# A change to a kernel

A Trainium2 kernel in raw Bass. Each change is traced through the code before it is run; then its result is given, and at the end why.

## The inputs

From the reference program:

~~~python
D_MODEL = 1024
BATCH = 1
SEQ = 512
DEPTH = 1
D_MIX = D_MODEL
D_REC = D_MIX // 2
D_ATT = D_MIX - D_REC
N_LRU_BLOCKS = 8
LRU_BLOCK = D_REC // N_LRU_BLOCKS
LRU_C = 8.0
CONV_WIDTH = 4
HEAD_DIM = 64
N_HEADS = D_ATT // HEAD_DIM
DILATED_PATTERNS = ((128, 1), (512, 4), (2048, 16))
ROPE_THETA = 10000.0
NORM_EPS = 1e-6
NEG_INF = -1e30
D_IN_PROJ = 2 * D_REC + 4 * D_ATT
SPLIT_IDX = (D_REC, 2 * D_REC, 2 * D_REC + D_ATT, 2 * D_REC + 2 * D_ATT, 2 * D_REC + 3 * D_ATT)
GRID_W = 64
CTX_LEN = 256
N_BRANCH = 3
BRANCH_WIDTH = D_MODEL // 2
POOL_WINDOWS = (2, 4, 8, 16)
POOL_GROUPS = len(POOL_WINDOWS)
POOL_GROUP_DIM = BRANCH_WIDTH // POOL_GROUPS
DIFF_HEAD_DIM = 64
DIFF_HEADS = BRANCH_WIDTH // (2 * DIFF_HEAD_DIM)
DIFF_V_DIM = 2 * DIFF_HEAD_DIM
DIFF_QK_WIDTH = DIFF_HEADS * 2 * DIFF_HEAD_DIM
DIFF_V_WIDTH = DIFF_HEADS * DIFF_V_DIM
ROPE_AXIS_FREQS = DIFF_HEAD_DIM // 4
Q_BLOCK = 128
RWKV_HEAD = 64
RWKV_HEADS = BRANCH_WIDTH // RWKV_HEAD
DECAY_LORA = 64
def setup_inputs(seed=0):
    out = dict(first_inputs(seed))
    for name, value in second_inputs(seed + 1).items():
        if name != "x":
            out[name + "_2"] = value
    return out
def setup_inputs(seed=0):
    import zlib
    import numpy as np
    out = dict(_drawn_inputs(seed))
    spreads = {}
    factors = {'conv_b': 3.531,
     'b_rg_a': 8.0,
     'b_rg_x': 8.0,
     'norm1_g_2': 4.24,
     'norm2_g_2': 3.234,
     'pool_scale_2': 3.405,
     'q_norm_g_2': 8.0,
     'k_norm_g_2': 8.0,
     'lambda_qk_2': 4.548,
     'subln_g_2': 27.596,
     'decay_w2_2': 6.55,
     'aaa_a0_2': 2.711,
     'aaa_a2_2': 3.628,
     'k_k_2': 22.417,
     'k_a_2': 3.399,
     'gn_w_2': 43.028,
     'gn_b_2': 64.0}
    for name, (base, spread) in spreads.items():
        noise = np.random.default_rng([zlib.crc32(name.encode()), seed]).standard_normal(out[name].shape)
        drawn = base * np.exp(spread * noise) if base else spread * noise
        out[name] = jnp.asarray(drawn.astype(out[name].dtype))
    for name, factor in factors.items():
        out[name] = (out[name] * factor).astype(out[name].dtype)
    return out
~~~

## The kernel

This version passes the check below. Parts that the changes do not touch are left out, as marked.

~~~python
import math
from contextlib import ExitStack
import numpy as np
import concourse.bass as bass
from concourse import mybir
F = mybir.dt.float32
I32 = mybir.dt.int32
U32 = mybir.dt.uint32
ALU = mybir.AluOpType
ACT = mybir.ActivationFunctionType
AX = mybir.AxisListType.X
D = 1024
S = 512
# ... lines 14 to 21 left out
NCOL = 57024
# ... lines 23 to 50 left out
ROPES, NROPE = offsets(ROPE_SPEC)
LNC_OFF = [0, 128, 384, 768]
LNC_N = 1280
# ... lines 54 to 61 left out
    def up(self, *name):
        self.n += 16
        self.at[name] = self.n
        return self.sem, 16
    def __getitem__(self, name):
        return self.sem, self.at.get(name if isinstance(name, tuple) else (name,), 0)
class Line:
# ... lines 69 to 73 left out
    def wait_ge(self, *tokens):
        for sem, value in tokens:
            if value > self.seen.get(id(sem), 0):
                self.seen[id(sem)] = value
                self.e.wait_ge(sem, value)
    def then_inc(self, *name):
        if not self.chain:
            self.ins.then_inc(self.sem, 1)
            self.n += 1
        assert self.dry or self.at[name] == self.n, name
        assert not self.dry or name not in self.at, name
        self.at[name] = self.n
        return self
    def mark(self, *name):
        self.at[name] = self.n
    def last(self):
        return self.sem, self.n
# ... lines 91 to 102 left out
    def dma(self, out, in_, signal, by_element=False):
        if by_element:
            self.e.dma_start(out, in_, allow_slow_non_contiguous=True).then_inc(*signal)
        else:
            self.e.dma_start(out, in_).then_inc(*signal)
# ... lines 108 to 114 left out
    def tt(self, out, a, b, op):
        self.begins()
        return self.ends(self.e.tensor_tensor(out, a, b, op))
# ... lines 118 to 122 left out
    def stt(self, out, a, s, b, op0, op1):
        self.begins()
        return self.ends(self.e.scalar_tensor_tensor(out=out, in0=a, scalar=s, in1=b, op0=op0, op1=op1))
# ... lines 126 to 152 left out
    def act(self, out, a, func, **kw):
        self.begins()
        return self.ends(self.e.activation(out, a, func, **kw))
    def mm(self, out, lhs, rhs, start, stop):
        return self.ends(self.e.matmul(out, lhs, rhs, start=start, stop=stop))
# ... lines 158 to 165 left out
    def take(self, ring, *name):
        i = self.turn.get(ring, 0)
        self.turn[ring] = i + 1
        banks = ring[i % len(ring)]
        banks = banks if isinstance(banks, tuple) else (banks,)
        tokens = [t for b in banks if self.who[b] is not None for t in self.freed.get(self.who[b], ())]
        for b in banks:
            self.who[b] = name
        if len(banks) == 1:
            self.place[name] = self.tile[:, banks[0], :]
        else:
            self.place[name] = self.tile[:, banks[0]:banks[-1] + 1, :].rearrange("p a b -> p (a b)")
        return tokens
    def __getitem__(self, name):
        return self.place[name if isinstance(name, tuple) else (name,)]
    def free(self, token, *name):
        self.freed[name] = (token,)
# ... lines 183 to 194 left out
class Arena:
    def __init__(self, tile, n, top=0):
        self.t, self.n, self.top = tile, n, top
    def get(self, w, dt=None, **dims):
        a = self.t[:, self.top:self.top + w]
        self.top += w
        assert self.top <= self.n, (self.top, self.n)
        if dt is not None:
            a = a.bitcast(dt)
        if dims:
            names = " ".join(dims)
            a = a.rearrange(f"p ({names}) -> p {names}", **dims)
        return a
def bc(ap, n):
    return ap.unsqueeze(2).broadcast_to([128, ap.shape[1], n])
# ... lines 210 to 222 stand in the diff
XBANK = (7,)
FBANK = (0, 1)
class Stream:
# ... lines 226 to 228 left out
        self.before = {c: order[n - len(bufs)] for n, c in enumerate(order) if n >= len(bufs)}
# ... lines 230 to 233 left out
    def landed(self, c):
        return self.count(c)["w", c]
# ... lines 236 to 238 left out
p1.00 p1.10 gate gate gate gate gate g1.00 gate g2.00 gate gate gate g1.10 gv.000 x1.00 a.000 kn0.00 g2.10 gate gate gv.100 u1.00 a.100 x1.10 kn0.10
kn1.00 u1.10 x2.00 gate p1.01 kn1.10 x2.10 gate p1.11 u2.00 gate x3.00 gate u3.00 gate x4.00 gate u2.10 u4.00 gate x5.00 gate x3.10 u5.00 gate gate
# ... lines 241 to 278 left out
def build(nc, T_):
# ... lines 280 to 283 left out
    xd = internal("xd", (128, 4096))
# ... lines 285 to 294 left out
    with ctx:
        A_ = ctx.enter_context(nc.sbuf_tensor("arena", [128, NCOL], F))
        PSUM = ctx.enter_context(nc.psum_tensor("psum", [128, 8, 512], F))
        def sem(n):
            return ctx.enter_context(nc.semaphore(n))
        T, V, A, G, Y = Line(sem("s_pe"), False), Line(sem("s_dve"), True), Line(sem("s_act"), True), \
            Line(sem("s_pool"), True), Line(sem("s_sp"), False)
        ps = Psum(PSUM)
        counts = []
        def dma(name):
            counts.append(Count(sem("d_" + name)))
            return counts[-1]
        d_par, d_cst, d_x, d_bias, d_lnc, d_pos, d_wbd, d_na = [
            dma(n) for n in ("par", "cst", "x", "bias", "lnc", "pos", "wbd", "na")]
        d_mod = [dma(f"mod{i}") for i in range(5)]
        d_g1, d_n1, d_n3, d_tb, d_xd, d_br, d_rw, d_gn = [
            dma(n) for n in ("g1", "n1", "n3", "tb", "xd", "br", "rw", "gn")]
# ... lines 312 to 314 left out
        d_rope, d_pw = dma("rope"), dma("pw")
        d_half = {(NP - 1, q): dma(f"half{q}") for q in (2, 3, 4, 5)}
        d_xg, d_yo = [dma("xg0"), dma("xg1")], [dma("yo0"), dma("yo1")]
        d_xgo, d_yoo = [dma("xgo0"), dma("xgo1")], [dma("yoo0"), dma("yoo1")]
# ... lines 319 to 325 stand in the diff
        cst, par, eps = ar.get(NCONST), ar.get(NPARAM), ar.get(4)
        cs, lamc, iov, iovn = ar.get(256, k=8, v=32), ar.get(1), ar.get(16, I32), ar.get(1, I32)
        C = {n: cst[:, a:b] for n, (a, b) in CONSTS.items()}
        P = {n: par[:, a:b] for n, (a, b) in COLS.items()}
        ident, ones = C["ident"], C["ones"]
        mark0 = ar.top
        X, HT = ar.get(4096, t=4, d=1024), ar.get(4096, k=8, s=512)
        base = ar.top
# ... lines 334 to 341 left out
        half_in = [r0[:, 2048 * i:2048 * i + 2048].rearrange("p (k n) -> p k n", k=4) for i in range(2)]
        sums_v = [bsum[:, 512 * i:512 * i + 512] for i in range(3)] + [sq1[:, 512 * i:512 * i + 512] for i in range(2)]
        piece_in = [A_[:, NCOL - 4096 + 1024 * i:NCOL - 3072 + 1024 * i].rearrange("p (k n) -> p k n", k=2) for i in range(2)]
        sums_g = [A_[:, NCOL - 2048 + 512 * i:NCOL - 1536 + 512 * i] for i in range(4)]
        dead = Arena(A_, 0, ar.top)
        GA, QT, KT = [ar.get(2048, m=4, s=512) for _ in range(3)]
        VN, GB = [ar.get(2048, t=4, s=512) for _ in range(2)]
# ... lines 349 to 354 stand in the diff
        lw = [lws[:, 4 * i:4 * i + 4] for i in range(8)]
        wbd, Sb3, Pb3, sqj = ar.get(1024), ar.get(512), ar.get(512), ar.get(512)
        sl = [r0[:, 512 * i:512 * (i + 1)] for i in range(8)]
# ... lines 358 to 364 left out
        ar.top = base + 2048
        small = ar.get(64)
        mark2 = ar.top
        TB = ar.get(NROPE)
        RP = {n: TB[:, a:b] for n, (a, b) in ROPES.items()}
        PW, lqb, SUB = ar.get(512, g=4, d=128), ar.get(256), ar.get(512)
        mark3 = ar.top
# ... lines 372 to 382 left out
        ar.top = mark2
# ... lines 384 to 394 left out
        ar.top = mark4
# ... lines 396 to 404 left out
        class Rec:
            def __init__(self, d):
# ... lines 407 to 409 left out
                gb, gk = [g_(1024, h=8, n=128) for _ in range(2)]
# ... lines 411 to 434 left out
        c4 = lambda n: slice(128 * n, 128 * n + 128)
# ... lines 436 to 439 left out
        ar.top = b01_top
# ... lines 441 to 444 left out
        ar.top = mark2 + 10240
# ... lines 446 to 468 left out
        ar.top = mark2 + 4096
        ht3 = [ar.get(1024) for _ in range(2)]
        tt_ = [ar.get(512) for _ in range(2)]
        ar.top = mark2 + 8192
# ... lines 473 to 475 left out
        ar.top = keep
# ... lines 477 to 486 left out
        ar.top = mark2 + 7168
# ... lines 488 to 498 left out
        wk = lambda c: W.buf(c).rearrange("p (k n) -> p k n", k=8)
        wq = lambda c: W.buf(c).rearrange("p (k n) -> p k n", k=4)
        q4 = lambda b: b.rearrange("p (q s) -> p q s", q=4)
        def load(c):
            if c in W.before:
                Y.wait_ge(T["w", W.before[c]])
# ... lines 505 to 509 left out
        def modulation_row(j):
            T.wait_ge(V["cs"], W.landed(j), *ps.take(ALL8, "mr", j))
# ... lines 512 to 517 left out
        def turn8(name, n, h, ring):
            for half in range(2):
                T.wait_ge(*ps.take(ring, name, n, half))
# ... lines 521 to 523 left out
                T.then_inc(name, n, half)
# ... lines 525 to 550 left out
        def pre_scalar():
# ... lines 552 to 558 left out
            A.act(sg, par[:, 0:24], ACT.Sigmoid).then_inc("cs_sg")
# ... lines 560 to 563 left out
            A.act(small1[:, 12:16], small1[:, 0:4], ACT.Sqrt, bias=eps[:, 0:1], scale=1.0 / D).then_inc("sq1")
# ... lines 565 to 577 left out
        def pre_vector():
# ... lines 579 to 593 left out
            for i in range(4):
                V.ts(ht1[i], X[:, i, :], small1[:, 24 + i:25 + i], None, ALU.mult).then_inc("n1", i)
            for i in range(4):
                turn8_dve("f1", i, HT, i)
# ... lines 598 to 600 left out
            for j in (2, 3):
                columns(j)
                o = mods[:, 4 * j:4 * j + 4]
                V.stt(o, o, 1.0, P["npre"][:, 4 * j - 8:4 * j - 4], ALU.add, ALU.mult).then_inc("gmod", j)
# ... lines 605 to 611 stand in the diff
            half_load(0)
            half_load(1)
            load(9)
            load(10)
            half_load(2)
            half_load(3)
# ... lines 618 to 623 stand in the diff
            G.dma(wbd, T_["w_rg"], d_wbd.up("wbd"))
            G.wait_ge(A["ht", 3])
            G.dma(LNC, T_["lnc"], d_lnc.up("lnc"))
        def proj1_tensor():
# ... lines 628 to 632 left out
            for t, (c, m) in enumerate(PROJ1):
                T.wait_ge(W.landed(c), *ps.take(ALL8, "p1", c, m))
                w, b = wk(c), ps["p1", c, m]
                for k in range(8):
                    if t == 0 and k % 4 == 0:
                        T.wait_ge(A["ht", 2 + k // 4], V["ht", 2 + k // 4])
                    if c < 10:
                        T.mm(b, w[:, k, c4(m)], HT[:, k, :], k == 0, k == 7)
                    else:
                        T.mm(b, HT[:, k, c4(m)], w[:, k, :], k == 0, k == 7)
                T.then_inc("p1", c, m)
# ... lines 644 to 648 left out
                    ada_tensor(ADA_SUMS["p1", t], ALL8)
            late.drain()
        def proj1_scalar():
            for t, (c, m) in enumerate(PROJ1):
# ... lines 653 to 658 left out
                b = ps["p1", c, m]
                if c not in (8, 9):
                    A.wait_ge(T["p1", c, m])
                if c == 6:
                    A.act(XA[:, m, 4:516], b, ACT.Copy).then_inc("xa", m)
                    ps.free(A.last(), "p1", c, m)
                elif c == 7:
                    A.act(GA[:, m, :], b, ACT.Sigmoid).then_inc("ga", m)
                elif c == 10:
# ... lines 668 to 675 stand in the diff
                o, raw, tmp = (QT if c == 8 else KT)[:, m, :], tm[m % 2], tm[2]
                b = ps["p1", c, m]
                V.wait_ge(T["p1", c, m])
                V.cp(raw, b).then_inc("raw1", c, m)
                ps.free(V.last(), "p1", c, m)
# ... lines 681 to 685 left out
                V.tt(o, o, tmp, ALU.add).then_inc("rope1", c, m)
# ... lines 687 to 697 left out
            for c in (c1, c2, c3):
                V.stt(ang, rk, -c, ang, ALU.mult, ALU.add)
# ... lines 700 to 702 left out
            V.ts(ru, ru, -1.0, math.pi / 2, ALU.mult, ALU.add).then_inc("ang")
            late = Late()
            for t, (c, m) in enumerate(PROJ1):
# ... lines 706 to 741 stand in the diff
            else:
                Y.wait_ge(T["mc", 3])
            Y.dma(half_in[n % 2].rearrange("p k n -> p (k n)"), T_["w"][ada_chunk(4 + n // 2), :, 2048 * (n % 2):2048 * (n % 2) + 2048],
# ... lines 745 to 757 stand in the diff
            if k % 4 == 3:
                V.then_inc("half", n // 4)
# ... lines 760 to 785 stand in the diff
                    T.mm(ps["ada", j][32 * t:32 * t + 32, 0:128], one_column(v), ada_sum(j, v)[:, c4(t)],
                         v == ADA_VECTORS[j][0], v == last)
            T.then_inc("ada", j)
        def ada_vector(j):
            p = ADA.index(j)
            V.wait_ge(T["ada", j])
            if p > 4:
                V.wait_ge(d_mod[p % 5]["mod", ADA[p - 5]])
            V.cp(arow[p % 5], ps["ada", j][:, 0:128]).then_inc("ada", j)
            ps.free(V.last(), "ada", j)
        def ada_gpsimd(j):
            p = ADA.index(j)
            G.wait_ge(V["ada", j], d_bias["mods2"])
            for v in ADA_VECTORS[j]:
                dst = mods1[j * 512:(j + 1) * 512] if j < 6 else mods2[v - 1, (j - 6) * 512:(j - 5) * 512]
                G.add(dst.rearrange("(t n) -> t n", t=4), arow[p % 5][v:128:32, :], d_mod[p % 5].up("mod", j))
        def mods_stored(j):
            p = ADA.index(j)
            return [d_mod[i % 5]["mod", ADA[i]] for i in range(max(0, p - 4), p + 1)]
        def lru_gpsimd():
# ... lines 806 to 824 stand in the diff
            m = t - 1
            if 0 <= m < 4:
                for j in range(2):
                    T.wait_ge(V["xc", m], d_wbd["wbd"], *ps.take(ALL8, "gate", m, j))
                    T.mm(ps["gate", m, j], wbd[:, c4(4 * j + m)], XC[:, m, :], True, True).then_inc("gate", m, j)
# ... lines 830 to 835 left out
        def lru_scalar(t):
            m = t - 1
            if 0 <= m < 4:
                r_, i_, a_, s_ = lru_sets[m]
                for j, (bn, dst) in enumerate((("b_a", r_), ("b_x", i_))):
                    A.wait_ge(T["gate", m, j])
                    A.act(dst, ps["gate", m, j], ACT.Sigmoid, bias=P[bn][:, m:m + 1])
# ... lines 843 to 845 left out
                A.act(s_, r_, ACT.Tanh, scale=lw[6][:, m:m + 1]).then_inc("th", m)
# ... lines 847 to 855 left out
            if t == 10:
                A.wait_ge(T["rs"])
                A.act(norm, ps["rs"], ACT.Sqrt, bias=eps[:, 0:1], scale=1.0 / 512).then_inc("rsr")
# ... lines 859 to 873 left out
        def lru_vector(t):
# ... lines 875 to 883 left out
            if 0 <= m < 4:
# ... lines 885 to 888 left out
                V.stt(s_, s_, 2.0, r_, ALU.mult, ALU.mult).then_inc("ms", m)
                V.tt(i_, i_, XC[:, m, :], ALU.mult)
            m = t - 4
            if 0 <= m < 4:
# ... lines 893 to 896 left out
                V.tt(XC[:, m, :], r_, GA[:, m, :], ALU.mult).then_inc("ya", m)
            if t == 11:
                V.wait_ge(A["rsr"])
                V.rec(norm, norm)
                for m in range(4):
                    V.stt(XC[:, m, :], XC[:, m, :], P["norm_rec"][:, m:m + 1], norm, ALU.mult, ALU.mult)
                V.then_inc("yan")
        IT1 = [(i, h) for i in range(4) for h in range(8)]
        def att_tensor():
            def scores(x):
                i, h = IT1[x]
# ... lines 908 to 913 stand in the diff
                if x + 1 < len(IT1):
                    scores(x + 1)
                if 0 <= x - 2 < len(IT1):
                    i, h = IT1[x - 2]
                    T.wait_ge(A["p1", x - 2], *ps.take(ABANK, "pt1", x - 2))
# ... lines 919 to 926 stand in the diff
                    i, h = IT1[x - 3]
                    if h == 0:
                        T.wait_ge(*ps.take(OBANK, "o1", i))
# ... lines 930 to 933 left out
                    T.then_inc("pv1", x - 3)
        def att_gated_tensor(i):
            T.wait_ge(V["yb", i], *ps.take(ABANK if i < 3 else YTBANK, "yt", i))
# ... lines 937 to 939 left out
        def att_scalar():
            for x in range(len(IT1) + 3):
                if x < len(IT1):
# ... lines 943 to 948 left out
                    A.act(Pb[x % 3][:, 0:n], Sb[x % 3][:, 0:n], ACT.Exp, bias=st1[:, 56 + x % 3:57 + x % 3],
                          accum_out=st1[:, a:a + 1]).then_inc("p1", x)
                if 0 <= x - 2 < len(IT1):
                    n = 128 * (IT1[x - 2][0] + 1)
                    A.wait_ge(T["pt1", x - 2])
                    if x > 3:
# ... lines 955 to 960 stand in the diff
                    A.act(sqj, YB[i % 2], ACT.Square, accum_out=st1[:, 40 + i:41 + i])
                if x in (12, 20, 28, 34):
                    i = (x - 12) // 8 if x < 34 else 3
                    A.act(st1[:, 44 + i:45 + i], st1[:, 40 + i:41 + i], ACT.Sqrt, bias=eps[:, 0:1],
                          scale=1.0 / 512).then_inc("yr", i)
        def att_gated_vector(i):
            V.wait_ge(T["yt", i])
            V.cp(YBT[:, :, c4(i)], q4(ps["yt", i])).then_inc("ybt", i)
            ps.free(V.last(), "yt", i)
        def att_vector():
            V.wait_ge(d_lnc["lnc"], d_na["na"])
            for x in range(len(IT1) + 3):
                if ("att", x - 1) in ADA_SUMS:
                    ada_vector(ADA_SUMS["att", x - 1])
                if x < len(IT1):
# ... lines 976 to 978 left out
                    if x > 2:
                        V.wait_ge(A["p1", x - 3])
# ... lines 981 to 986 stand in the diff
                    i = IT1[x - 3][0]
                    ri, y, b = st1[:, 24 + 8 * (i % 2):32 + 8 * (i % 2)], YB[i % 2], ps["o1", i]
                    V.wait_ge(A["p1", x - 3])
                    V.rec(ri, st1[:, 8 + 8 * (i % 2):16 + 8 * (i % 2)])
                    V.wait_ge(T["pv1", x - 3])
                    if i > 1:
# ... lines 993 to 1000 stand in the diff
                    V.wait_ge(A["yr", i])
                    V.rec(st1[:, 48 + i:49 + i], st1[:, 44 + i:45 + i])
                    V.stt(y, y, st1[:, 48 + i:49 + i], nbb, ALU.mult, ALU.mult).then_inc("yb", i)
        NORMS = [0, 1, 4, 2, 5, 3]
        TURNS = {1: [0], 2: [4, 1], 3: [5, 2]}
        def out1_sync():
# ... lines 1007 to 1022 stand in the diff
                for hf in range(2):
                    if (i, hf) == (1, 1):
                        att_gated_tensor(3)
                    T.wait_ge(W.landed(12 + hf), V["ybt", i], *ps.take(ALL8, "mix", i, hf))
                    w, b = wk(12 + hf), ps["mix", i, hf]
# ... lines 1028 to 1032 left out
                if ("out1", i) in ADA_SUMS:
                    ada_tensor(ADA_SUMS["out1", i], ALL8)
                for n in TURNS.get(i, ()):
                    T.wait_ge(V["h2", n])
                    turn8("f2", n, ht2[NORMS.index(n) % 2], ALL8)
            T.wait_ge(W.landed(26), A["f2", 2, 0], V["f2", 2, 1], *ps.take(ALL8, "p2", "pool", 0))
            for k in range(8):
                T.mm(ps["p2", "pool", 0][:, 0:384], wk(26)[:, k, c4(0)], HT[:, k, 0:384], k == 0, k == 7)
# ... lines 1041 to 1045 left out
        def out1_scalar():
            def rms(x, n):
                A.act(sq2, x, ACT.Square, accum_out=nst[:, n:n + 1])
                A.act(nst[:, 16 + n:17 + n], nst[:, n:n + 1], ACT.Sqrt, bias=eps[:, 0:1], scale=1.0 / D).then_inc("nst", n)
            A.wait_ge(T["pv1", 31], V["yb", 3])
# ... lines 1051 to 1067 left out
        def out1_vector():
# ... lines 1069 to 1078 left out
            for i in range(4):
# ... lines 1080 to 1090 left out
                V.tt(X[:, i, :], X[:, i, :], mx, ALU.add).then_inc("x1", i)
# ... lines 1092 to 1095 left out
                normed(X[:, i, :], i, gs1, sh1)
                if i in (1, 2):
                    normed(CX[:, i - 1, :], 3 + i, gsc, shc)
                if ("out1", i) in ADA_SUMS:
                    ada_vector(ADA_SUMS["out1", i])
            turn8_dve("f2", 3, HT, 3)
            V.mark("end1")
        end1 = lambda: (T["end1"], V["end1"], A["end1"])
# ... lines 1104 to 1106 left out
        before = {b: a for a, b in zip([("start", 0)] + TILES2, TILES2)}
# ... lines 1108 to 1110 left out
                 "kc": lambda m: tmd[2 * (m % 2)][:, 0:256]}
        wide = lambda n: 256 if n == "kc" else 512
        def proj2_sync():
# ... lines 1114 to 1125 stand in the diff
        def proj2_tensor():
            def pooled(m):
                yield
                T.wait_ge(V["pool", m], d_pw["pw"], *ps.take(ALL8, "pw", m))
                T.mm(ps["pw", m], PW[:, m, :], pt[(m + 1) % 2][:, 0:512], True, True).then_inc("pw", m)
# ... lines 1131 to 1141 left out
            for n, m in TILES2:
                c = CHUNK2[n]
                if (n, m) != ("pool", 0):
                    T.wait_ge(W.landed(c), *ps.take(ALL8, "p2", n, m))
# ... lines 1146 to 1161 left out
        def proj2_scalar():
            def normed(n, m):
# ... lines 1164 to 1172 left out
                A.act(sq_of[n](m), ps["bs", n, m][:, 0:w], ACT.Sqrt, bias=eps[:, 0:1], scale=1.0 / 64).then_inc("rt", n, m)
                ps.free(A.last(), "bs", n, m)
            late = Late()
            A.wait_ge(*end1())
            for n, m in TILES2:
                if n == "pool":
# ... lines 1179 to 1182 left out
                    if m == 3:
                        A.wait_ge(V["lq"])
                        A.act(small[:, 42:44], small[:, 40:42], ACT.Exp).then_inc("lq")
# ... lines 1186 to 1194 left out
        def proj2_vector():
            def pooled(m):
                w, u = 2 << m, PP[:, m, :]
                V.wait_ge(A["pool", m])
                if m:
                    V.wait_ge(T["pw", m - 1])
# ... lines 1201 to 1207 left out
                V.wait_ge(d_rope["rope"])
# ... lines 1209 to 1211 left out
                V.wait_ge(T["pw", m])
                V.ts(B0[:, m, :], ps["pw", m], P["pscale"][:, m:m + 1], None, ALU.mult).then_inc("b0", m)
                ps.free(V.last(), "pw", m)
            def normed(n, m):
# ... lines 1216 to 1219 left out
                V.stt(raw, ps["p2", n, m][:, 0:w], P["qn" if n == "q" else "kn"], sq, ALU.mult, ALU.mult).then_inc("nrm", n, m)
# ... lines 1221 to 1231 left out
            V.wait_ge(*end1())
            V.zero(PP).then_inc("pz")
            for n, m in TILES2:
# ... lines 1235 to 1240 left out
                if (n, m) == ("pool", 3):
                    V.ts(P["qn"], P["qn"], 0.125, None, ALU.mult)
                    V.wait_ge(d_tb["sub"])
# ... lines 1244 to 1246 left out
                    V.red(small[:, 41:42], lqb[:, 128:192], ALU.add).then_inc("lq")
                    V.wait_ge(A["lq"])
# ... lines 1249 to 1259 left out
        def diff_tensor():
# ... lines 1261 to 1265 left out
            def entry(fi, ks):
                if ks[0] == 0:
                    T.wait_ge(W.landed(30), *ps.take(FBANK, "p3", fi))
# ... lines 1269 to 1301 left out
        def diff_scalar():
            A.wait_ge(T["end2"], V["end2"], d_br["b0"])
            for x in range(NX + 4):
# ... lines 1305 to 1335 left out
                if 0 <= x - 4 < NX and IT2[x - 4][1] == 3:
# ... lines 1337 to 1340 left out
                    A.act(st2[:, 36:40], st2[:, 52:56], ACT.Sqrt, scale=1.0 / 128).then_inc("yd", i)
            A.mark("end3")
        def diff_vector():
# ... lines 1344 to 1347 left out
            for x in range(NX + 5):
# ... lines 1349 to 1355 left out
                if 0 <= x - 1 < NX:
# ... lines 1357 to 1361 left out
                    V.stt(p[0], p[1], rc, p[0], ALU.mult, ALU.subtract).then_inc("mix2", x - 1)
                if 0 <= x - 4 < NX and IT2[x - 4][1] == 3:
# ... lines 1364 to 1367 left out
                    V.stt(st2[:, 52:56], s4, 128.0 * EPS, st2[:, 32:36], ALU.mult, ALU.add).then_inc("yv", i)
                if 0 <= x - 5 < NX and IT2[x - 5][1] == 3:
# ... lines 1370 to 1375 left out
                    V.stt(y, y, -LAM1, SUB, ALU.mult, ALU.mult).then_inc("yd", i)
# ... lines 1377 to 1390 left out
        def proj3_sync():
            for c in (30, 31, 32, 33):
                load(c)
            Y.wait_ge(*mods_stored(17))
# ... lines 1395 to 1398 left out
        def proj3_gpsimd():
            G.wait_ge(*end3(), *mods_stored(17))
            for dst, n in ((W2, "decay_w2"), (A2, "aaa_a2"), (G2, "gate_w2"), (MK, "masks")):
                G.dma(dst, T_[n], d_rw.up(n))
        def proj3_tensor():
# ... lines 1404 to 1418 left out
            for c, m, fi in TILES3:
                T.wait_ge(W.landed(c))
# ... lines 1421 to 1551 left out
        half = lambda a, lv: a.rearrange("p h (b two m) -> p h b two m", two=2, m=1 << lv)
# ... lines 1553 to 1570 left out
        def finish_tensor(c, ring, n):
# ... lines 1572 to 1574 left out
            T.wait_ge(*ps.take(ring, "fg", c))
# ... lines 1576 to 1578 left out
            T.wait_ge(V["fy", c], *ps.take(ring, "ft", c))
# ... lines 1580 to 1583 left out
        def finish_scalar(c, st, n):
# ... lines 1585 to 1587 left out
            A.act(st[:, 16:24], st[:, 8:16], ACT.Sqrt, bias=eps[:, 1:2], scale=1.0 / 64).then_inc("fr", c)
# ... lines 1589 to 1622 left out
        def rec_tensor(step, d, n, h_, fin):
            B, c = recs[d], recs[d].order[n]
            GB, GK, AR, KNB, TT, ring = B.GB[n % 2], B.GK[n % 2], B.AR[n % 2], B.KNB[n % 2], B.TT[n % 2], B.ring
            if step == "p1":
                for k in range(2):
                    T.wait_ge(*ps.take(ring, "wa", d, n, k))
# ... lines 1629 to 1633 left out
            elif step in ("g1", "g2"):
# ... lines 1635 to 1637 left out
                for q in range(2):
                    T.wait_ge(*ps.take(ring, "g", d, n, nm, q))
# ... lines 1640 to 1646 left out
            elif step in ("kn0", "kn1"):
                j = int(step[2])
                T.wait_ge(V["kb%d" % j, d, n], *ps.take(ring, "kn", d, n, j))
# ... lines 1650 to 1652 left out
            elif step == "co":
                if lat(d, n):
                    T.wait_ge(V["e2", d, n], *ps.take(ring, "co", d, n))
# ... lines 1656 to 1658 left out
            elif step[0] == "x":
                lv = int(step[1])
                T.wait_ge(V["ti", d, n, lv - 1], *ps.take(ring, "lx", d, n, lv))
# ... lines 1662 to 1835 left out
        def rec_vector(step, d, n, h_, fin):
            B, c = recs[d], recs[d].order[n]
            GB, GK, AR, TT = B.GB[n % 2], B.GK[n % 2], B.AR[n % 2], B.TT[n % 2]
# ... lines 1839 to 2040 left out
        def route_tensor():
# ... lines 2042 to 2076 left out
            def first(i):
                T.wait_ge(V["p0", i])
                for half in range(2):
                    if i == 0:
                        T.wait_ge(*ps.take(SIX, "tn", 0, half))
                    for q in range(4):
                        T.mm(ps["tn", 0, half][:, c4(q)], X[:, i, c4(4 * half + q)], P0[:, i, :], (i, q) == (0, 0), (i, q) == (3, 3))
                    if i == 3:
                        T.then_inc("tn", 0, half)
# ... lines 2086 to 2130 left out
        def route_scalar():
            ss = small
            def turned(i, half):
                A.wait_ge(T["f4", i, half])
                A.act(HT[:, 4 * half:4 * half + 4, c4(i)], q4(ps["f4", i, half]), ACT.Copy).then_inc("f4", i, half)
# ... lines 2136 to 2150 left out
            for i in range(4):
# ... lines 2152 to 2161 left out
                A.act(ht3[i % 2], X[:, i, :], ACT.Copy, scale=ss[:, 16 + i:17 + i]).then_inc("h3", i)
# ... lines 2163 to 2177 left out
        def route_vector():
# ... lines 2179 to 2186 left out
            def norm(i):
                V.wait_ge(A["sq", i])
                V.stt(ss[:, 8 + i:9 + i], ss[:, i:i + 1], EPS, ss[:, 4 + i:5 + i], ALU.add, ALU.add).then_inc("sm", i)
# ... lines 2190 to 2215 left out
            def place(i):
# ... lines 2217 to 2224 left out
                V.stt(P0[:, i, :], at_row(i, 1), M0[:, i, 1:2], P0[:, i, :], ALU.mult, ALU.add).then_inc("p0", i)
# ... lines 2226 to 2340 left out
        def piece(p, q):
# ... lines 2342 to 2372 left out
        def expert_enter_tensor(T, V, A, ps, p, j, W_):
            w = [W_.buf((p, 2 * j + s)).rearrange("p (k n) -> p k n", k=8) for s in range(2)]
            parted = W_ is WE and (p, 2 * j) in d_half
            landed = [W_.landed((p, 2 * j + s)) for s in range(2)]
            T.wait_ge(*[d_half[p, 2 * j + s]["half"] for s in range(2)] if parted else landed, A["xt", p], V["xt", p], *ps.take(ALL8, "en", p, j))
            for k in range(8):
                if parted and k == 4:
                    T.wait_ge(*landed)
# ... lines 2381 to 2393 left out
        def expert_leave_tensor(T, A, ps, p, W_):
# ... lines 2395 to 2397 left out
            for depth in ((0, 1), (2, 3)) if parted else ((0, 1, 2, 3),):
                T.wait_ge(*[d_half[p, q]["half"] if parted and 0 in depth else W_.landed((p, q)) for q in (4, 5)])
# ... lines 2400 to 2410 left out
        def experts_tensor(T, V, A, ps, W_, xg, n, over_slots=lambda p: None):
# ... lines 2412 to 2429 left out
        def experts_vector(T, V, A, ps, n, first, yo, over_slots=iter(()), gating=lambda: None):
# ... lines 2431 to 2465 left out
        def experts_scalar(T, V, A, ps, n, gating=lambda: None):
# ... lines 2467 to 2482 left out
            for p in range(n + 1):
                if p < n:
# ... lines 2485 to 2487 left out
                    A.act(SGm[p % 2], ps["en", p, 0], ACT.Sigmoid).then_inc("sg", p)
# ... lines 2489 to 2622 left out
            else:
                fork(e, over_scalar, oA)
        def gpsimd_program(e):
# ... lines 2626 to 2632 stand in the diff
            rec_gpsimd()
            merge_gpsimd()
            route_gpsimd()
# ... lines 2636 to 2773 left out
        before = (t < s) if d == 0 else (t > s)
# ... lines 2775 to 2800 left out
def arrays_of(i):
    i = {k: np.asarray(v) for k, v in i.items()}
    a = {
# ... lines 2804 to 2809 left out
        "pool_w_2": i["pool_w_2"], "lambda_qk_2": i["lambda_qk_2"], "subln": np.tile(i["subln_g_2"][0], 4),
# ... lines 2811 to 2827 left out
~~~

## The check

Each version is built for the chip and then run in the instruction-level simulator with its race detector on. The run must end, and the outputs must be finite and agree with the reference within bounds. A version can fail by a data race, a semaphore race, a deadlock, NaN or inf, wrong values, a read of memory that it has not written, or a refusal by the build. The simulator fills memory that was never written with NaN and refuses most reads of bytes that still belong to an earlier tile.

## Change 1, to the kernel above

~~~diff
--- before.py
+++ after.py
@@ -210,13 +210,13 @@
 def bm(ap, n):
     return ap.unsqueeze(1).broadcast_to([128, n, ap.shape[1]])
 ALL8 = (0, 1, 2, 3, 4, 5, 6, 7)
-MBANK = (7,)
+MBANK = (7, 0)
 GBANK = (5,)
 BRBANK = (0, 1, 3, 4, 5, 7)
 LBANK = (0, 1, 2, 3, 4, 5, 6)
-ABANK = (1, 2, 3, 4, 0)
+ABANK = (1, 2, 3, 4)
 OBANK = (5, 6)
-YTBANK = (4,)
+YTBANK = (5,)
 SPAIR = ((0, 1), (2, 3))
 TPAIR = ((4, 5),)
 YBANK = (6,)
@@ -319,7 +319,7 @@
         d_sp, d_kr, d_gw = [dma(f"sp{i}") for i in range(3)], [dma("kr0"), dma("kr1")], [dma(f"gw{i}") for i in range(3)]
         d_b4 = [dma("b40"), dma("b41")]
         d_gs, d_gl = dma("gs"), [dma(f"gl{i}") for i in range(8)]
-        d_ah, d_ap = [dma("ah0"), dma("ah1")], [dma("ap0"), dma("ap1")]
+        d_ah, d_ap, d_aq = [dma("ah0"), dma("ah1")], [dma("ap0"), dma("ap1")], dma("aq")
         ar = Arena(A_, NCOL - 4096)
         wbufs = [ar.get(4096) for _ in range(3)]
         W = Stream(wbufs, [dma(f"w{i}") for i in range(3)], MAIN_CHUNKS)
@@ -349,6 +349,7 @@
         tm = [ar.get(512) for _ in range(6)]
         LNC = ar.get(LNC_N)
         COS, SIN = ar.get(512), ar.get(512)
+        quarter_in = [A_[:, t0:t0 + 1024].rearrange("p (k n) -> p k n", k=2) for t0 in (*[ar.top - 1024 - LNC_N - 3072 + 1024 * i for i in range(3)], ar.top - 1024)]
         dead.n = ar.top
         lws, nbb, st1, nst = ar.get(32), ar.get(512), ar.get(64), ar.get(64)
         posb, ang, rk, ru = tm[0].bitcast(I32), tm[1], tm[2], tm[3]
@@ -605,7 +606,7 @@
                 for k in (4 * j - 8, 4 * j - 6):
                     V.ts(HT[:, k, :], HT[:, k, :], mods[:, 8 + k:9 + k], mods[:, k:k + 1], ALU.mult, ALU.add)
                 V.then_inc("ht", j)
-        PROJ1 = [(c, m) for c in (6, 7, 8, 9, 10, 11) for m in range(4)]
+        PROJ1 = [(c, m) for c in (6, 7, 8, 9, 10) for m in range(4)]
         def proj1_sync():
             for c in (6, 7, 8):
                 load(c)
@@ -618,6 +619,9 @@
             load(11)
             for n in (4, 5, 6, 7):
                 half_load(n)
+            Y.wait_ge(V["rope1", 9, 3])
+            for n in range(4):
+                Y.dma(quarter_in[n].rearrange("p k n -> p (k n)"), T_["w"][ada_chunk(8), :, 1024 * n:1024 * n + 1024], d_aq.up(n))
         def proj1_gpsimd():
             G.wait_ge(T["w", 2])
             G.dma(posb, T_["positions"][0, :].partition_broadcast(128), d_pos.up("pos"))
@@ -668,8 +672,6 @@
                     A.wait_ge(V["yan"])
                     A.act(VN[:, m, :], b, ACT.Copy).then_inc("v1", m)
                     ps.free(A.last(), "p1", c, m)
-                elif c == 11:
-                    A.act(GB[:, m, :], b, ACT.Sigmoid).then_inc("gb", m)
                 lru_scalar(t)
         def proj1_vector():
             def rotate(c, m):
@@ -706,36 +708,37 @@
                 if c in (8, 9):
                     late.add(rotate(c, m))
                 else:
-                    if c in (7, 11):
-                        g = (GA if c == 7 else GB)[:, m, :]
-                        V.wait_ge(A["ga" if c == 7 else "gb", m])
+                    if c == 7:
+                        g = GA[:, m, :]
+                        V.wait_ge(A["ga", m])
                         V.tt(g, g, ps["p1", c, m], ALU.mult)
                         ps.free(V.last(), "p1", c, m)
                     late.step()
                 lru_vector(t)
                 if ("p1", t - 1) in ADA_SUMS:
                     ada_vector(ADA_SUMS["p1", t - 1])
-                for n in range(*ADA_ROWS.get(t, (0,))):
+                for n in range(*ADA_ROWS.get(("p1", t), (0,))):
                     ada_rows_vector(n)
                 if t == 0:
                     V.wait_ge(A["sincos"])
                     V.ts(SIN, SIN, C["sgn"], None, ALU.mult)
                     lru_start_vector()
             late.drain()
-        ADA = (4, 8, 5, 6, 9, 7, 10, 11, 12, 13, 14, 15, 16, 17)
-        BY_VECTOR = (4, 5, 6, 7)
+        ADA = (4, 5, 6, 7, 9, 8, 10, 11, 12, 13, 14, 15, 16, 17)
+        BY_VECTOR, BY_POOL = (4, 5, 6, 7, 8), (9, 10, 11, 12, 13, 14, 15, 16, 17)
         ADA_VECTORS = {j: (0,) if j < 6 else (1, 2) if j < 10 else (1,) for j in ADA}
-        ADA_SUMS = {("p1", 11): 4, ("p1", 13): 8, ("p1", 16): 5, ("p1", 19): 6, ("p1", 20): 9, ("p1", 21): 7, ("p1", 22): 10,
-                    ("att", 0): 11, ("att", 4): 12, ("att", 18): 13, ("att", 30): 14, ("out1", 1): 15, ("out1", 3): 16, ("pool", 2): 17}
-        ADA_ROWS = {7: (0, 2), 8: (2, 4), 9: (4, 8), 10: (8, 10), 13: (10, 13), 14: (13, 16), 15: (16, 18), 16: (18, 21),
-                    17: (21, 24), 18: (24, 28), 19: (28, 32)}
-        BY_POOL = [(j, v) for j in range(8, 18) for v in ADA_VECTORS[j]]
+        ADA_SUMS = {("p1", 12): 4, ("p1", 16): 5, ("att", 0): 6, ("att", 8): 7, ("att", 12): 9, ("att", 20): 8, ("out1", 0): 10, ("out1", 1): 11,
+                    ("out1", 3): 12, ("pool", 1): 13, ("pool", 3): 14, ("q", 1): 15, ("k", 0): 16, ("k", 2): 17}
+        ADA_ROWS = {("p1", 9): (0, 6), ("p1", 10): (6, 8), ("p1", 12): (8, 10), ("p1", 13): (10, 13), ("p1", 14): (13, 17), ("p1", 15): (17, 19),
+                    ("p1", 16): (19, 21), ("p1", 17): (21, 25), ("p1", 18): (25, 29), ("p1", 19): (29, 32),
+                    **{("att", 2 * n + 2): (32 + n, 33 + n) for n in range(8)}}
+        POOL_SUMS = [(j, v) for j in BY_POOL for v in ADA_VECTORS[j]]
         ada_chunk = lambda j: j if j < 6 else 8 + j
         one_column = lambda v: cs.rearrange("p k v -> p (k v)")[:, 16 - v:48 - v]
         def ada_sum(j, v):
             if j in BY_VECTOR:
-                return sums_v[{(4, 0): 0, (5, 0): 1, (6, 1): 2, (6, 2): 3, (7, 1): 4, (7, 2): 0}[j, v]]
-            return sums_g[BY_POOL.index((j, v)) % 4]
+                return sums_v[{(4, 0): 0, (5, 0): 1, (6, 1): 2, (6, 2): 3, (7, 1): 4, (7, 2): 0, (8, 1): 1, (8, 2): 2}[j, v]]
+            return sums_g[POOL_SUMS.index((j, v)) % 4]
         def half_load(n):
             if n > 1:
                 Y.wait_ge(V["half", n - 2])
@@ -745,13 +748,15 @@
                   d_ah[n % 2].up("half", n))
         def ada_rows_vector(n):
             j, k = 4 + n // 8, n % 8
-            w = half_in[n // 4 % 2][:, k % 4, :]
-            if k % 4 == 0:
+            w = half_in[n // 4 % 2][:, k % 4, :] if j < 8 else quarter_in[k // 2][:, k % 2, :]
+            if j == 8:
+                V.wait_ge(d_aq[3])
+            elif k % 4 == 0:
                 V.wait_ge(d_ah[n // 4 % 2]["half", n // 4])
             for v in ADA_VECTORS[j]:
                 if k == 0:
-                    if (j, v) == (7, 2):
-                        V.wait_ge(T["ada", 4])
+                    for other in {(7, 2): (4,), (8, 1): (5,), (8, 2): (6,)}.get((j, v), ()):
+                        V.wait_ge(T["ada", other])
                     V.ts(ada_sum(j, v), w, cs[:, k, v:v + 1], None, ALU.mult)
                 else:
                     V.stt(ada_sum(j, v), w, cs[:, k, v:v + 1], ada_sum(j, v), ALU.mult, ALU.add)
@@ -760,26 +765,26 @@
         def piece_load(n):
             if n > 1:
                 G.wait_ge(G["piece", n - 2])
-            G.dma(piece_in[n % 2].rearrange("p k n -> p (k n)"), T_["w"][ada_chunk(8 + n // 4), :, 1024 * (n % 4):1024 * (n % 4) + 1024],
+            G.dma(piece_in[n % 2].rearrange("p k n -> p (k n)"), T_["w"][ada_chunk(BY_POOL[n // 4]), :, 1024 * (n % 4):1024 * (n % 4) + 1024],
                   d_ap[n % 2].up("piece", n))
         def ada_rows_gpsimd(n):
-            j, q = 8 + n // 4, n % 4
+            j, q = BY_POOL[n // 4], n % 4
             G.wait_ge(d_ap[n % 2]["piece", n])
             for v in ADA_VECTORS[j][::-1]:
-                s = BY_POOL.index((j, v))
+                s = POOL_SUMS.index((j, v))
                 if q == 0 and s > 3:
-                    G.wait_ge(T["ada", BY_POOL[s - 4][0]])
+                    G.wait_ge(T["ada", POOL_SUMS[s - 4][0]])
                 for k in range(2):
                     w, by = piece_in[n % 2][:, k, :], cs[:, 2 * q + k, v:v + 1]
                     if q == 0 and k == 0:
                         G.ts(sums_g[s % 4], w, by, None, ALU.mult)
                     else:
-                        t = w if v == 1 else sqj
+                        t = w if v == 1 else wbd[:, 0:512]
                         G.ts(t, w, by, None, ALU.mult)
                         G.tt(sums_g[s % 4], sums_g[s % 4], t, ALU.add)
             G.then_inc("piece", n)
         def ada_tensor(j, ring):
-            T.wait_ge(V["half", 2 * j - 7] if j in BY_VECTOR else G["piece", 4 * j - 29], *ps.take(ring, "ada", j))
+            T.wait_ge(V["half", 2 * j - 7] if j in BY_VECTOR else G["piece", 4 * j - 33], *ps.take(ring, "ada", j))
             last = ADA_VECTORS[j][-1]
             for v in ADA_VECTORS[j]:
                 for t in range(4):
@@ -806,19 +811,29 @@
             G.dma(nbb, T_["norm_att"].partition_broadcast(128), d_na.up("na"))
             G.dma(mods1, T_["bias1"], d_bias.up("mods1"))
             G.dma(mods2, T_["bias2"], d_bias.up("mods2"))
-            STORES = {9: (4,), 10: (8,), 14: (5,), 17: (6,), 18: (9,), 20: (7,), 22: (10,), 23: (11,), 25: (12,), 29: (13,), 33: (14,), 37: (15,)}
+            STORES = {1: 4, 3: 5, 4: 6, 6: 7, 7: 9, 12: 8, 20: 10, 24: 11, 28: 12, 31: 13, 34: 14}
+            G.wait_ge(T["p1", 8, 2])
             piece_load(0)
             piece_load(1)
-            for n in range(40):
+            for n in range(36):
                 ada_rows_gpsimd(n)
-                if n + 2 < 40:
+                if n + 2 < 36:
                     piece_load(n + 2)
-                for j in STORES.get(n, ()):
-                    ada_gpsimd(j)
-                if n == 16:
+                if n in STORES:
+                    ada_gpsimd(STORES[n])
+                if n == 5:
                     G.wait_ge(V["yan"], *mods_stored(5))
                     G.dma(G1, mods1[2048:3072].partition_broadcast(128), d_g1.up("g1"))
                     G.dma(np_, T_["norm_post"].partition_broadcast(128), d_g1.up("np"))
+                if n == 25:
+                    G.wait_ge(T["pv1", 31], V["ybt", 3], A["yr", 3])
+                    G.dma(TB, T_["ropes"], d_rope.up("rope"))
+                    G.dma(PW, T_["pool_w_2"][0].rearrange("g c d -> c g d"), d_pw.up("pw"))
+                if n == 30:
+                    G.wait_ge(*end1())
+                    G.dma(lqb, T_["lambda_qk_2"][0].rearrange("a b -> (a b)").partition_broadcast(128), d_tb.up("lq"))
+                    G.dma(SUB, T_["subln"].partition_broadcast(128), d_tb.up("sub"))
+                    G.dma(xd, X.rearrange("p t d -> p (t d)"), d_xd.up("x"))
         lru_sets = [(QT[:, m, :], KT[:, m, :], VN[:, m, :], GB[:, m, :]) for m in range(4)]
         squares, norm = [GB[:, m, :] for m in range(4)], VN[:, 0, :]
         def lru_tensor(t):
@@ -908,6 +923,14 @@
                 n, hb, m = 128 * (i + 1), 64 * (h % 2), h // 2
                 T.wait_ge(*ps.take(ABANK, "s1", x))
                 T.mm(ps["s1", x][:, 0:n], QT[hb:hb + 64, m, c4(i)], KT[hb:hb + 64, m, 0:n], True, True).then_inc("s1", x)
+            def gate_rows(i, k):
+                if k == 0:
+                    T.wait_ge(W.landed(11), *ps.take(MBANK, "p1", 11, i))
+                T.mm(ps["p1", 11, i], HT[:, k, c4(i)], wk(11)[:, k, :], k == 0, k == 7)
+                if k == 7:
+                    T.then_inc("p1", 11, i)
+                    if i == 3:
+                        T.mark("w", 11)
             T.wait_ge(V["rope1", 9, 3], A["v1", 3])
             scores(0)
             for x in range(len(IT1) + 3):
@@ -919,8 +942,10 @@
                     for j in range(i + 1):
                         T.tr(ps["pt1", x - 2][:, c4(j)], Pb[(x - 2) % 3][:, c4(j)], ident)
                     T.then_inc("pt1", x - 2)
+                if x < 32:
+                    gate_rows(x // 8, x % 8)
                 if ("att", x) in ADA_SUMS:
-                    ada_tensor(ADA_SUMS["att", x], MBANK)
+                    ada_tensor(ADA_SUMS["att", x], ABANK)
                 if x % 8 == 0 and x > 15:
                     att_gated_tensor((x - 16) // 8)
                 if 0 <= x - 3 < len(IT1):
@@ -955,6 +980,10 @@
                         A.wait_ge(T["pv1", x - 4])
                     A.act(PTb[(x - 2) % 2][:, 0:n], ps["pt1", x - 2][:, 0:n], ACT.Copy).then_inc("pt1", x - 2)
                     ps.free(A.last(), "pt1", x - 2)
+                if x in (8, 16, 24, 32):
+                    i = x // 8 - 1
+                    A.wait_ge(T["p1", 11, i])
+                    A.act(GB[:, i, :], ps["p1", 11, i], ACT.Tanh, scale=0.5).then_inc("gb", i)
                 if x in (11, 19, 27, 34):
                     i = (x - 11) // 8 if x < 34 else 3
                     A.wait_ge(V["yg", i])
@@ -981,6 +1010,13 @@
                     V.stt(s[:, 0:n], ps["s1", x][:, 0:n], 0.125, LNC[:, o:o + n], ALU.mult, ALU.add)
                     ps.free(V.last(), "s1", x)
                     V.red(st1[:, 56 + x % 3:57 + x % 3], s[:, 0:n], ALU.max, negate=True).then_inc("m1", x)
+                for n in range(*ADA_ROWS.get(("att", x), (0,))):
+                    ada_rows_vector(n)
+                if x in (9, 17, 25, 33):
+                    i = x // 8 - 1
+                    V.wait_ge(A["gb", i])
+                    V.stt(GB[:, i, :], GB[:, i, :], 1.0, ps["p1", 11, i], ALU.add, ALU.mult)
+                    ps.free(V.last(), "p1", 11, i)
                 if x % 8 == 0 and x > 15:
                     att_gated_vector((x - 16) // 8)
                 if 0 <= x - 3 < len(IT1) and IT1[x - 3][1] == 7:
@@ -993,8 +1029,7 @@
                         V.wait_ge(T["yt", i - 2])
                     V.tt(y.rearrange("p (h d) -> p h d", h=8), b.rearrange("p (h d) -> p h d", h=8), bc(ri, 64), ALU.mult)
                     ps.free(V.last(), "o1", i)
-                    V.wait_ge(A["gb", i])
-                    V.tt(y, y, GB[:, i, :], ALU.mult).then_inc("yg", i)
+                    V.stt(y, y, 0.5, GB[:, i, :], ALU.mult, ALU.mult).then_inc("yg", i)
                 if x in (14, 22, 30, 34):
                     i = (x - 14) // 8 if x < 34 else 3
                     y = YB[i % 2]
@@ -1007,16 +1042,13 @@
             row = lambda v, i: mods2[v, i * 1024:(i + 1) * 1024].partition_broadcast(128)
             load(12)
             load(13)
-            Y.wait_ge(T["pv1", 31], V["yb", 3], V["yan"], A["yr", 3], *mods_stored(7))
+            Y.wait_ge(T["pv1", 31], V["yb", 3], V["yan"], A["yr", 3], *mods_stored(8))
             Y.dma(CX, ctx_in, d_n1.up("cx"))
             Y.dma(shc, row(1, 0), d_n1.up("shc"))
             Y.dma(gsc, row(1, 1), d_n1.up("gsc"))
             Y.dma(n1, T_["norm1_g_2"].partition_broadcast(128), d_n1.up("n1"))
             Y.dma(sh1, row(0, 0), d_n3.up("sh1"))
             Y.dma(gs1, row(0, 1), d_n3.up("gs1"))
-        def out1_gpsimd():
-            G.wait_ge(T["pv1", 31], V["ybt", 3], A["yr", 3])
-            G.dma(TB, T_["ropes"], d_rope.up("rope"))
         def out1_tensor():
             T.wait_ge(V["yan"])
             for i in range(4):
@@ -1114,12 +1146,7 @@
             for c in (26, 27, 28, 29):
                 load(c)
         def proj2_gpsimd():
-            G.dma(PW, T_["pool_w_2"][0].rearrange("g c d -> c g d"), d_pw.up("pw"))
-            G.wait_ge(*end1())
-            G.dma(lqb, T_["lambda_qk_2"][0].rearrange("a b -> (a b)").partition_broadcast(128), d_tb.up("lq"))
-            G.dma(SUB, T_["subln"].partition_broadcast(128), d_tb.up("sub"))
-            G.dma(xd, X.rearrange("p t d -> p (t d)"), d_xd.up("x"))
-            for j in (16, 17):
+            for j in (15, 16, 17):
                 ada_gpsimd(j)
             G.wait_ge(V["b0", 3])
             G.dma(brd[0], B0.rearrange("p m s -> p (m s)"), d_br.up("b0"))
@@ -2626,7 +2653,6 @@
             G.begin(e, e is None)
             proj1_gpsimd()
             lru_gpsimd()
-            out1_gpsimd()
             proj2_gpsimd()
             diff_gpsimd()
             proj3_gpsimd()
~~~

### Trace

1. Hunks in order.
 - Rings: MBANK (7,) to (7, 0), ABANK loses bank 0, YTBANK 4 to 5.
 - New semaphore `d_aq`.
 - `quarter_in`: three 1024-column views over tm, one over COS/SIN.
 - PROJ1 loses chunk 11 (24 tiles to 20). `proj1_sync` gains four DMAs after `rope1 9,3`.
 - The chunk-11 sigmoid and multiply leave proj1.
 - ADA order, BY_VECTOR (gains 8), BY_POOL, ADA_SUMS and ADA_ROWS are rewritten; sums_v slots 1 and 2 are reused by j=8.
 - The Pool scratch goes from `sqj` to `wbd[:, 0:512]`; Pool pieces go from 40 to 36; STORES is rewritten; the TB, PW, lqb, SUB and xd DMAs move into the Pool loop.
 - Attention gains `gate_rows`, a Tanh, and two stt in place of multiplies.
 - `out1_sync` waits `mods_stored(8)`; `out1_gpsimd` goes; `proj2_gpsimd` stores 15, 16, 17.

2. `quarter_in` addresses. After `COS, SIN`, ar.top-1024 is COS, minus 1280 is LNC, minus 3072 is tm[0]. Quarters 0 to 2 cover tm[0..5] exactly, quarter 3 covers COS and SIN, and LNC is skipped. Is anything there still read? Sync waits `V["rope1", 9, 3]`, the last rotation on the in-order Vector queue. A's writing of COS/SIN was already awaited by Vector (`A["sincos"]`). Whether the attention buffers Sb, Pb, PTb or YB alias tm is in lines left out; `sl` gives eight slices of r0, and `Sb3, Pb3, sqj` are separate, so nothing printed puts them in tm.

3. `d_aq`. `up(n)` sets at[(0,)]=16 through at[(3,)]=64. `V.wait_ge(d_aq[3])` looks up (3,) and waits 64, the full total of four DMAs. An intermediate sum of increments cannot meet 64, which is the Trainium skill's DMA page's condition for shared semaphores. This closes.

4. Vector rows for half chunks. `("p1", 9)` covers rows 0-5, 10: 6-7, 12: 8-9, 13: 10-12, 14: 13-16, 15: 17-18, 16: 19-20, 17: 21-24, 18: 25-28, 19: 29-31; all 32, the last at the last tile. Row 16 at t=14 needs half 4, which Sync issues after `load(11)` (T w 8, tile 11) and V half 2 (row 11, t=13). Row 28 at t=18 needs V half 5 (row 23, t=17). No circle.

5. Rows for j=8 run at att x=2,4,...,16: n=32..39, k=0..7, `quarter_in[k // 2][:, k % 2, :]`. `V.then_inc("half", n // 4)` gives half 8 at n=35 and half 9 at n=39 (x=16). `ada_tensor(8)` waits half 2*8-7=9, at x=20. Slots 1 and 2 belonged to (5,0) and (6,1): the waits on T ada 5 (p1 16) and ada 6 (att 0) precede the overwrite at x=2. (7,2) waits ada 4 (p1 12) before row 24 at t=17. Closed. bsum now lives until att 20 and sq1 until att 8; what aliases them is in lines left out.

6. Pool sums. POOL_SUMS indices: (9,1)=0, (9,2)=1, 10=2, 11=3, 12=4, 13=5, 14=6, 15=7, 16=8, 17=9. Waits at q=0: 12 and 13 on ada 9, 14 on 10, 15 on 11, 16 on 12, 17 on 13. `4 * j - 33` gives 3 for j=9 and 35 for j=17, the last of 36 pieces.

7. Does wbd still serve the gates? `G.wait_ge(T["p1", 8, 2])` is tile 10; the last gate is at lru t=4, earlier on the PE. The Trainium skill's tensor page says matmuls start and complete in program order, so the gate reads are done. It also removes a sharing with A's Square into sqj. The cs read follows transitively, since PE waited `V["cs"]` for the modulation rows.

8. Does the Pool loop deadlock?
 - n=1 stores 4 (V at p1 13), n=3 stores 5 (p1 17), n=4 stores 6 (att 1), n=6 stores 7 (att 9), n=7 stores 9 (att 13; piece 3 is done), n=12 stores 8 (att 21; V needs mod 4, done).
 - n=20 waits ada 10 (out1 0, needs piece 7). n=24 waits ada 11 (out1 1, piece 11). n=28 waits ada 12 (out1 3, piece 15).
 - n=30 waits end1. Out1 needs from Pool only G1 (n=5), mods_stored(8) (n=12) and pieces up to 15.
 - n=31 stores 13 (pool 1), n=32 waits T ada 13, n=34 stores 14 (pool 3). Vector at pool 3 needs `d_tb["sub"]`, issued at n=30. PW came at n=25, before `pooled` needs it.
 - ada 15, 16, 17 need pieces 27, 31, 35, and V needs mod 10, 11, 12, stored by n=28. No cycle.
 The proj2 hooks for keys ("q",1), ("k",0), ("k",2) are in lines left out.

9. arow ring and `mods_stored`. p=5 (j=8) waits mod 4, p=6 (10) mod 5, through p=13 (17) mod 12: consistent. `mods_stored(8)` covers p=1..5: 5, 6, 7, 9, 8. Row (0,1) needs 8 and 9, row (0,0) 6 and 7: all present. `mods_stored(5)` is 4 and 5, what G1 reads.

10. TB and PW at n=25. The wait removed with `out1_gpsimd` is repeated there word for word. Before, the Pool reached it after storing 15 (V at out1 1); now after storing 11, also V at out1 1. Vector progress is not lost. lqb, SUB and xd keep `end1()`. G1 at n=5 now follows V ada 6 at att 1, later than the former V ada 5.

11. `gate_rows`. x=0..31 gives i=x//8, k=x%8, so tile i ends at x=8i+7. MBANK alternates 7, 0, 7, 0; no other printed take in attention touches these banks, so an open group is not cleared by another's start. i=2 (x=16) waits the free of i=0, which V gives at x=9. HT stays intact: its out1 writers follow f2 transposes, later on the same PE queue. `T.mark("w", 11)` at the last tile keeps a name for the next load into that buffer, otherwise it would be lost with PROJ1's chunk 11. HT's other aliases are not printed.

12. Gate arithmetic. A writes tanh(g/2) into GB at x=8,16,24,32 after `T["p1", 11, i]`; V forms (tanh+1)*g at x=9,17,25,33 with one PSUM input; V then does y*0.5*GB at x=10,18,26,34. That equals y*g*sigmoid(g), since sigmoid is (1+tanh(g/2))/2. The range ends at 34, so all fire, in this order. GB's former users: T rs is awaited by A before its Sqrt, and squares belong to A. The removed V wait on gb is replaced at x=9.

13. ABANK with four banks. Trip 0: s1 0→1, s1 1→2, ada 6→3; trip 1: s1 2→4; trip 2: s1 3→1 (V trip 0), pt1 0→2 (V trip 1); trip 3: s1 4→3 (ada 6, V trip 1). Trip 8: ada 7 takes s1 8's bank, freed by V trip 8 from a score issued at T trip 7. Trip 9: s1 10 takes pt1 5's (A trip 7), pt1 7 takes s1 9's (V trip 9, before V waits gb). Trip 16: yt 0 takes s1 16's, freed before V waits for yt 0. Each waits on work already issued.

14. Could YTBANK (5) hang? yt 3 is taken after mix 0,0, mix 0,1, ada 10 and mix 1,0. If one of them held bank 5, yt 3 would wait on its read, by A or V, and V's place for `att_gated_vector(3)` is not printed. Known ALL8 takes: four mr, eight f1, 20 p1, 8 gates, one rs, two ada, and probably four mc and eight rot1: 55, so the mixes begin at bank 7: 7, 0, 1, 2, then yt 3 at 5, mix 1,1 at 3, ada 11 at 4. By the same count the earlier version begins at 0 and reaches 0, 1, 2 before its bank 4. The choice fits the count. Bank 5's earlier owner o1 2 is freed at x=26. This rests on inferred hidden takes.

15. Weighing. No printed line yields a race, a cycle or a wrong value. The riskiest accesses are the quarter DMA over tm/COS/SIN, closed by `Y.wait_ge(V["rope1", 9, 3])`, and bank 5 for yt 3. What remains is hidden aliasing of tm, HT, bsum and arow under longer lifetimes; a race would be the first form. The forecast is a pass.

Verdict before the run: it passes the check (chance of passing: 75 in 100).

### Result

The version passed the check. It also gave the right result on a Trainium2 chip.

## Why change 1 passed

A near version failed with a data race:

~~~text
RaceCondition: Single-core race (core 0)
WRITE(arena) without proper synchronization with prior op READ(arena) which is Pool instruction #43, but this WRITE is only synchronized with Pool instructions through #4.
Prior Instruction I-16178 :  PL TensorTensor wait:S[s_pool]>=25 out=[dt.float32@arena_set+55488:[[57024, 128], [1, 512]]] in=[dt.float32@arena_set+55488:[[57024, 128], [1, 512]], dt.float32@arena_set+51716:[[57024, 128], [1, 512]]] op=AluOpType.add  update:S[s_pool]++1
[cut]
~~~

From that version to this one:

~~~diff
--- before.py
+++ after.py
@@ -217,5 +217,5 @@
 ABANK = (1, 2, 3, 4)
 OBANK = (5, 6)
-YTBANK = (2,)
+YTBANK = (5,)
 SPAIR = ((0, 1), (2, 3))
 TPAIR = ((4, 5),)
@@ -780,5 +780,5 @@
                         G.ts(sums_g[s % 4], w, by, None, ALU.mult)
                     else:
-                        t = w if v == 1 else sqj
+                        t = w if v == 1 else wbd[:, 0:512]
                         G.ts(t, w, by, None, ALU.mult)
                         G.tt(sums_g[s % 4], sums_g[s % 4], t, ALU.add)
@@ -829,4 +829,10 @@
                     G.wait_ge(T["pv1", 31], V["ybt", 3], A["yr", 3])
                     G.dma(TB, T_["ropes"], d_rope.up("rope"))
+                    G.dma(PW, T_["pool_w_2"][0].rearrange("g c d -> c g d"), d_pw.up("pw"))
+                if n == 30:
+                    G.wait_ge(*end1())
+                    G.dma(lqb, T_["lambda_qk_2"][0].rearrange("a b -> (a b)").partition_broadcast(128), d_tb.up("lq"))
+                    G.dma(SUB, T_["subln"].partition_broadcast(128), d_tb.up("sub"))
+                    G.dma(xd, X.rearrange("p t d -> p (t d)"), d_xd.up("x"))
         lru_sets = [(QT[:, m, :], KT[:, m, :], VN[:, m, :], GB[:, m, :]) for m in range(4)]
         squares, norm = [GB[:, m, :] for m in range(4)], VN[:, 0, :]
@@ -1141,9 +1147,4 @@
                 load(c)
         def proj2_gpsimd():
-            G.dma(PW, T_["pool_w_2"][0].rearrange("g c d -> c g d"), d_pw.up("pw"))
-            G.wait_ge(*end1())
-            G.dma(lqb, T_["lambda_qk_2"][0].rearrange("a b -> (a b)").partition_broadcast(128), d_tb.up("lq"))
-            G.dma(SUB, T_["subln"].partition_broadcast(128), d_tb.up("sub"))
-            G.dma(xd, X.rearrange("p t d -> p (t d)"), d_xd.up("x"))
             for j in (15, 16, 17):
                 ada_gpsimd(j)
~~~

The move of sum 9 from `("p1", 20)` to `("att", 12)` is where this could break. For v = 2 the Pool forms its products in a scratch and adds them to `sums_g`.

The near version used `sqj`. Its message names a Pool TensorTensor with output at 55488, which is 57024 - 2048 + 512, so `sums_g[1]`, which serves indices 1, 5 and 9 of POOL_SUMS. The piece buffers begin at 57024 - 4096 = 52928, so the operand at 51716 is not `w` but `sqj`, and only index 1, (9, 2), uses that. The writer is not named; it is likely `A.act(sqj, YB[i % 2], ACT.Square, ...)`. That Square first runs at x = 11 after `V["yg", 0]`, which needs `pv1` 7, issued by the PE at x = 10. The PE waits for piece 3 of the Pool only at x = 12, so nothing orders the Square after the Pool read.

In the earlier kernel `sqj` was safe: ada 9 at tile 20 waited `G["piece", 7]` on the PE, ahead of every score.

Here `t = w if v == 1 else wbd[:, 0:512]` leaves `sqj` to ScalarE. The last gate matmuls read `wbd` at t = 4, and `G.wait_ge(T["p1", 8, 2])` waits for tile 10. The Trainium skill's tensor page says matmuls complete in program order. The deciding rule, an ordering wait before overwriting bytes another engine reads, comes from the message.

The trace in hindsight. The forecast was right. Step 7 decided it: it checked `wbd` against the last gate and named the sharing of `sqj` that goes away, though without tracing why that sharing had become unsafe once ada 9 moved to x = 12. Steps 2, 5, 11 and 14 rested partly on left-out aliases or takes, and step 8 on left-out hooks. The pass settles, for the simulator, the doubts over tm, HT, bsum and bank 5 for yt 3; the right result on the chip is the separate evidence there. Whether bank 2, which the count of step 14 gives to mix 1,0, would also have hung the near version is not shown.

To carry over. When a sum on one engine is moved later in the schedule, check every scratch it shares with another engine: the wait that ordered the two may have moved with it.
